# A change to a kernel

A Trainium2 kernel in raw Bass. Each change is traced through the code before it is run; then its result is given, and at the end why.

## The inputs

From the reference program:

~~~python
D_MODEL = 2048
BATCH = 1
SEQ = 512
DEPTH = 1
NORM_EPS = 1e-6
SSD_D_INNER = D_MODEL
SSD_HEAD_DIM = 64
SSD_N_HEADS = SSD_D_INNER // SSD_HEAD_DIM
SSD_D_STATE = 128
SSD_N_GROUPS = 8
SSD_CONV_WIDTH = 4
SSD_CONV_DIM = SSD_D_INNER + 2 * SSD_N_GROUPS * SSD_D_STATE
SSD_CHUNK = 128
HG_D = D_MODEL
HG_N_HEADS = 16
HG_K_DIM = HG_D // HG_N_HEADS
HG_V_DIM = HG_D // HG_N_HEADS
HG_KEY_TOTAL = HG_N_HEADS * HG_K_DIM
HG_VAL_TOTAL = HG_N_HEADS * HG_V_DIM
HG_CHUNK = 64
PEER_HEADS = 8
PEER_N_KEYS = 128
PEER_N_EXPERTS = PEER_N_KEYS * PEER_N_KEYS
PEER_TOPK = 16
PEER_D_QUERY = 256
PEER_D_HALF = PEER_D_QUERY // 2
PEER_TOKEN_BLOCK = 128
IN_SIZES = (SSD_D_INNER, SSD_CONV_DIM, SSD_N_HEADS, HG_KEY_TOTAL, HG_KEY_TOTAL, HG_VAL_TOTAL, HG_D, D_MODEL, D_MODEL)
IN_DIM = SSD_D_INNER + SSD_CONV_DIM + SSD_N_HEADS + 2 * HG_KEY_TOTAL + HG_VAL_TOTAL + HG_D + 2 * D_MODEL
kernel_name = 'hybrid_ssd_hgrn2_peer_block'
_drawn_inputs = setup_inputs
def setup_inputs(seed: int = 0) -> dict:
    key = jax.random.key(seed)
    ks = jax.random.split(key, 24)
    f32 = jnp.float32
    nrm = lambda k, shp, sc: jax.random.normal(k, shp, f32) * sc
    dt0 = jnp.exp(jax.random.uniform(ks[5], (DEPTH, SSD_N_HEADS), f32, np.log(1e-3), np.log(1e-1)))
    return {
        'x': jax.random.normal(ks[0], (BATCH, SEQ, D_MODEL), f32),
        'norm_mix_w': 1.0 + nrm(ks[1], (DEPTH, D_MODEL), 0.02),
        'w_in': nrm(ks[2], (DEPTH, D_MODEL, IN_DIM), D_MODEL ** -0.5),
        'ssd_conv_w': nrm(ks[3], (DEPTH, SSD_CONV_WIDTH, SSD_CONV_DIM), SSD_CONV_WIDTH ** -0.5),
        'ssd_conv_b': nrm(ks[4], (DEPTH, SSD_CONV_DIM), 0.02),
        'ssd_dt_bias': dt0 + jnp.log(-jnp.expm1(-dt0)),
        'ssd_a_log': jnp.log(jax.random.uniform(ks[6], (DEPTH, SSD_N_HEADS), f32, 1.0, 16.0)),
        'ssd_d': 1.0 + nrm(ks[7], (DEPTH, SSD_N_HEADS), 0.1),
        'ssd_norm_w': 1.0 + nrm(ks[8], (DEPTH, SSD_D_INNER), 0.02),
        'hg_lb': nrm(ks[9], (DEPTH + 1, HG_KEY_TOTAL), 0.1),
        'hg_norm_w': 1.0 + nrm(ks[10], (DEPTH, HG_V_DIM), 0.02),
        'w_ssd_br': nrm(ks[11], (DEPTH, SSD_D_INNER, D_MODEL), SSD_D_INNER ** -0.5),
        'w_hg_br': nrm(ks[12], (DEPTH, HG_D, D_MODEL), HG_D ** -0.5),
        'w_out': nrm(ks[13], (DEPTH, D_MODEL, D_MODEL), D_MODEL ** -0.5),
        'norm_ffn_w': 1.0 + nrm(ks[14], (DEPTH, D_MODEL), 0.02),
        'peer_w_q': nrm(ks[15], (DEPTH, D_MODEL, PEER_HEADS * PEER_D_QUERY), D_MODEL ** -0.5),
        'peer_sub_keys': nrm(ks[16], (DEPTH, PEER_HEADS, 2, PEER_N_KEYS, PEER_D_HALF), PEER_D_HALF ** -0.5),
        'peer_u': nrm(ks[17], (DEPTH, PEER_N_EXPERTS, D_MODEL), D_MODEL ** -0.5),
        'peer_v': nrm(ks[18], (DEPTH, PEER_N_EXPERTS, D_MODEL), PEER_HEADS ** -0.5),
        'final_norm_w': 1.0 + nrm(ks[19], (D_MODEL,), 0.02),
    }
def setup_inputs(seed=0):
    import zlib
    import numpy as np
    out = dict(_drawn_inputs(seed))
    spreads = {}
    factors = {'ssd_norm_w': 31.002,
     'hg_lb': 5.271,
     'hg_norm_w': 44.831,
     'final_norm_w': 24.684,
     'norm_ffn_w': 16.513}
    for name, (base, spread) in spreads.items():
        noise = np.random.default_rng([zlib.crc32(name.encode()), seed]).standard_normal(out[name].shape)
        drawn = base * np.exp(spread * noise) if base else spread * noise
        out[name] = __import__('jax').numpy.asarray(drawn.astype(out[name].dtype))
    for name, factor in factors.items():
        out[name] = (out[name] * factor).astype(out[name].dtype)
    return out
~~~

## The kernel

This version passes the check below. Parts that the changes do not touch are left out, as marked.

~~~python
from contextlib import ExitStack, contextmanager
import numpy as np
import concourse.bass as bass
from concourse import mybir
F32 = mybir.dt.float32
F32R = mybir.dt.float32r
U32 = mybir.dt.uint32
ALU = mybir.AluOpType
# ... lines 9 to 14 stand in the diff
KT = D // P
CH = 128
NC = T // CH
EPS = 1e-6
SSD_GROUPS = 8
SSD_HEADS = 32
HPG = SSD_HEADS // SSD_GROUPS
HD = 64
SSD_TILES = 6
CONV = 4
HG_HEADS = 16
HG_TILES = 4
LEVELS = 7
HALVES = [CH >> (l + 1) for l in range(LEVELS)]
PEER_HEADS = 8
KEYS = 128
# ... lines 31 to 34 left out
OWN = CH
REST = T - OWN
NEG = -3.0e38
# ... lines 38 to 41 left out
class Chain:
    def __init__(self, engine, done):
        self.engine, self.done = engine, done
        self.start, self.at, self.per, self.turn = 0, 0, 0, 0
    def after(self, ins):
        self.at += 1
        ins.then_inc(self.done, 1)
        self.engine.wait_ge(self.done, self.turn * self.per + (self.start + self.at))
    def enter(self, turn, per):
        self.start, self.at, self.per, self.turn = self.start + self.at, 0, per, turn
    def leave(self, turns):
        assert self.at == self.per, (self.at, self.per)
        self.start, self.at, self.per, self.turn = self.start + turns * self.per, 0, 0, 0
# ... lines 55 to 58 left out
        def sem(name):
            made.append(ctx.enter_context(nc.semaphore(f"{stage}_{name}")))
            return made[-1]
# ... lines 62 to 67 left out
class Ring:
    def __init__(self, nc, ctx):
        sb = lambda n, dt: ctx.enter_context(nc.sbuf_tensor(f"ring_{n}", [P, 2, D], dt))
        sem = lambda n: ctx.enter_context(nc.semaphore(f"ring_{n}"))
        self.raw, self.high, self.low = sb("raw", F32), sb("high", F32R), sb("low", F32R)
        self.landed = [sem("landed0"), sem("landed1")]
        self.high_ready, self.low_ready, self.used = sem("high_ready"), sem("low_ready"), sem("used")
        self.base = 0
def load_tile(sp, ring, slot, tile, n):
    sp.wait_ge(ring.low_ready, ring.base + n - 1)
    into = ring.raw[:, slot]
    if len(tile.shape) == 3:
        into = into.rearrange("p (a d) -> p a d", a=2)
    sp.dma_start(into, tile).then_inc(ring.landed[slot], 16)
# ... lines 82 to 87 left out
def split_high(nc, act, ring, slot, n, pair):
    act.wait_ge(ring.landed[slot], 16 * pair + (8 * ring.base + 16))
    act.wait_ge(ring.used, ring.base + n + 1)
    nc.scalar.activation(ring.high[:, slot], ring.raw[:, slot], ACT.Copy).then_inc(ring.high_ready, 1)
def split_low(nc, pool, ring, slot, n):
    pool.wait_ge(ring.high_ready, ring.base + n + 1)
    nc.gpsimd.tensor_tensor(ring.low[:, slot], ring.raw[:, slot], ring.high[:, slot].bitcast(F32),
                            ALU.subtract).then_inc(ring.low_ready, 1)
# ... lines 96 to 99 left out
def product(nc, out, high, low, x_high, x_low, steps=range(KT), tokens=slice(0, T),
            wait_piece=None):
    for k in steps:
        if wait_piece is not None and k % PIECE == 0:
            wait_piece(k // PIECE + 1)
        m = slice(k * P, (k + 1) * P)
        nc.tensor.matmul(out, high[:, m], x_high[:, k, tokens], start=(k == 0), stop=False, skip_group_check=True)
        nc.tensor.matmul(out, high[:, m], x_low[:, k, tokens], start=False, stop=False, skip_group_check=True)
        last = nc.tensor.matmul(out, low[:, m], x_high[:, k, tokens], start=False, stop=(k == KT - 1),
                                skip_group_check=True)
    return last
def norm_stage(nc, name, src, weight, work, ones, eps, load=None, split=None, store=None, ring=None,
               first_tiles=None, keep=None, mean=None):
    with ExitStack() as ctx:
        sem = ctx.enter_context(semaphores(nc, name))
        scaled_in = src if mean is None else work
        summed_before = mean is not None
        if mean is None:
            mean = ctx.enter_context(nc.psum_tensor(f"{name}_mean", [P, T], F32))
        rstd = ctx.enter_context(nc.sbuf_tensor(f"{name}_rstd", [P, T], F32))
        landed = [sem(f"landed{q}") for q in range(4)]
        squared, summed, rooted, scaled, high_done, stored, act_done = (
            sem(n) for n in ("squared", "summed", "rooted", "scaled", "high_done", "stored", "act_done"))
# ... lines 123 to 178 left out
        def _(pe):
            if ring is not None:
                nc.tensor.nop().then_inc(ring.used, 2)
            if not summed_before:
                for k in range(KT):
                    pe.wait_ge(squared, k // QUARTER + 1)
                    last = nc.tensor.matmul(mean[:], ones, work[:, k], start=(k == 0), stop=(k == KT - 1))
                last.then_inc(summed, 1)
        @block.vector
        def _(dve):
            for k in range(KT):
                if not summed_before:
                    dve.wait_ge(squared, k // QUARTER + 1)
                ins = nc.vector.tensor_scalar(scaled_in[:, k], src[:, k], weight[:, k:k + 1], None, ALU.mult)
# ... lines 193 to 199 left out
def ssd_stage(nc, dram, ring, h, const, y_out, following):
    G = SSD_GROUPS
    with ExitStack() as ctx:
        sb = lambda n, s, dt=F32: ctx.enter_context(nc.sbuf_tensor(f"sb_ssd_{n}", s, dt))
        ps = lambda n, s: ctx.enter_context(nc.psum_tensor(f"ssd_{n}", s, F32))
        sem = ctx.enter_context(semaphores(nc, "ssd"))
# ... lines 206 to 215 left out
        ones = sb("ones", [P, P], F32R)
# ... lines 217 to 226 left out
        rstd = sb("rstd", [P, T])
# ... lines 228 to 242 left out
        norm_w = sb("norm_w", [P, KT])
        acc = [ps(f"acc{i}", [P, T]) for i in range(2)]
# ... lines 245 to 251 left out
        acc_read = sem("acc_read")
        tanh_done = sem("tanh_done")
# ... lines 254 to 258 left out
        a_done = sem("a_done")
        decayed = sem("decayed")
        mixed_ready = sem("mixed_ready")
        b_done = sem("b_done")
        state_ready = sem("state_ready")
        y_read = sem("y_read")
        gated = sem("gated")
        squared = sem("squared")
        summed = sem("summed")
        rooted = sem("rooted")
# ... lines 269 to 280 left out
            def store(f):
                sp.wait_ge(y_ready, f + 1)
                for t in range(2):
                    sp.dma_start(one(y_out[ds(2 * f + t, 1)]), y_norm[:, t]).then_inc(y_stored, 16)
# ... lines 285 to 347 left out
        def _(pe):
# ... lines 349 to 360 left out
            def turn(dst, src, done):
                for c in range(NC):
                    last = nc.tensor.transpose(dst[:, c * P:(c + 1) * P], src[:, c * CH:(c + 1) * CH],
                                               const["ident"])
                last.then_inc(done, 1)
            def part_a(p, c):
                pe.wait_ge(steps_ready, NC * p + c + 1)
                pe.wait_ge(decayed, NC * p + c + 1)
                high, low = (x[:].rearrange("p h l -> p (h l)") for x in (steps_high, steps_low))
                for o, lhs in ((ps_decay, later), (ps_decay0, ones)):
                    nc.tensor.matmul(o[:], lhs[:], high, start=True, stop=False)
                    nc.tensor.matmul(o[:], lhs[:], low, start=False, stop=True)
                tok = slice(c * CH, (c + 1) * CH)
                nc.tensor.matmul(ps_turn[:, 0:CH], act_in[:, 2, tok], act_in[:, 3, tok],
                                 start=True, stop=True).then_inc(a_done, 1)
            def part_b(p, c):
# ... lines 377 to 381 left out
                for head in range(HPG):
                    part = slice(HD * (head % 2), HD * (head % 2) + HD)
                    o = ps_y[head // 2][part, c * CH:(c + 1) * CH]
                    last = nc.tensor.matmul(o, xdt[:, c, head * HD:(head + 1) * HD], mixed[:, head],
                                            start=True, stop=(c == 0), skip_group_check=True)
                    if c > 0:
                        last = nc.tensor.matmul(o, state[:, head], c_dec[:, head], start=False, stop=True,
                                                skip_group_check=True)
                if c < NC - 1:
                    last = nc.tensor.matmul(ps_state[:], b_tok[:, c], x_dec[:].rearrange("p h d -> p (h d)"),
                                            start=True, stop=True)
                last.then_inc(b_done, 1)
            def body(u, proj, comp, fin):
                p, f = u - 1, u - 2
                for s in range(SSD_TILES):
                    n = SSD_TILES * u + s
                    def half(i):
                        return product(nc, acc[s % 2][:], ring.high[:, s % 2], ring.low[:, s % 2], h[0], h[1],
                                       range(i * KT // 2, (i + 1) * KT // 2))
# ... lines 401 to 412 left out
                    if s == 1:
                        if fin:
                            pe.wait_ge(squared, f + 1)
                            pe.wait_ge(decayed, NC * f + NC + 1)
                            for t in range(2):
                                last = nc.tensor.matmul(ps_decay[:], const["ones"], y_sq[:, t],
# ... lines 419 to 440 left out
        def _(dve):
# ... lines 442 to 472 left out
            def convolve(u, s):
                src, dst = acc[s % 2], conv[:, s]
# ... lines 475 to 477 left out
                for back in range(1, CONV):
                    ins = v.scalar_tensor_tensor(dst[:, back:], src[:, :T - back], w(CONV - 1 - back),
# ... lines 480 to 495 left out
            def make_steps(p, c):
                for steps, part in ((steps_high, adt_high[:].bitcast(F32)), (steps_low, adt[:])):
                    ins = v.tensor_tensor(steps[:], const["upto"].unsqueeze(1).to_broadcast([P, HPG, CH]),
# ... lines 499 to 501 left out
            def next_state(p, c):
                dve.wait_ge(b_done, NC * p + c + 1)
                new = ps_state[:].rearrange("p (h d) -> p h d", h=HPG)
                if c == 0:
                    v.tensor_copy(state[:], new).then_inc(state_ready, 1)
                else:
                    chain.after(v.tensor_tensor(state[:], state[:],
                                                chunk_dec[:].unsqueeze(2).to_broadcast([P, HPG, HD]), ALU.mult))
                    v.tensor_tensor(state[:], state[:], new, ALU.add).then_inc(state_ready, 1)
# ... lines 511 to 523 left out
            def body(u, proj, comp, fin):
                p, f = u - 1, u - 2
                for s in range(SSD_TILES):
                    if s == 0:
                        if fin:
                            dve.wait_ge(b_done, NC * f + NC)
                            for t in range(2):
                                ins = v.scalar_tensor_tensor(y[:, t], act_in[:, t], d_col[:, ds(2 * f + t, 1)],
                                                             ps_y[t][:], ALU.mult, ALU.add)
                            ins.then_inc(y_read, 1)
# ... lines 534 to 547 left out
                    if s == 1:
                        if proj:
                            convolve(u, 1)
                            sigmoid(u, 0)
                        if comp:
                            take_x(p, 1)
                        if fin:
                            dve.wait_ge(rooted, f + 2)
                            dve.wait_ge(y_stored, 32 * f + 32)
                            for t in range(2):
                                ins = v.scalar_tensor_tensor(y_norm[:, t], y[:, t], norm_w[:, ds(2 * f + t, 1)],
                                                             rstd[:], ALU.mult, ALU.mult)
                            ins.then_inc(y_ready, 1)
                    if s == 2:
                        if comp:
                            dve.wait_ge(turned, 3 * p + 3)
                            v.tensor_copy(b_tok[:].rearrange("p c n -> p (c n)"), ps_turn[:]).then_inc(turned_read, 1)
                        if proj:
                            convolve(u, 2)
                            sigmoid(u, 1)
                        if comp:
                            mix(p, 0)
                            make_steps(p, 1)
                    if s >= 3:
                        if proj:
# ... lines 573 to 577 left out
                        if comp:
                            next_state(p, s - 3)
# ... lines 580 to 582 left out
                if proj:
                    sigmoid(u, SSD_TILES - 1)
            body(0, True, False, False)
            body(1, True, True, False)
            with dve.Fori(2, G) as u:
                chain.enter(u - 2, 4 * 3 + 4 + 2 + 1)
                body(u, True, True, True)
            chain.leave(G - 2)
            body(G, False, True, True)
            body(G + 1, False, False, True)
    ring.base += G * SSD_TILES
def hg_stage(nc, dram, ring, h, const, y_out, following):
    H = HG_HEADS
    L7, L8, LK, LQ = LEVELS, LEVELS + 1, LEVELS + 2, LEVELS + 3
    with ExitStack() as ctx:
        sb = lambda n, s, dt=F32: ctx.enter_context(nc.sbuf_tensor(f"sb_hg_{n}", s, dt))
        ps = lambda n, s: ctx.enter_context(nc.psum_tensor(f"hg_{n}", s, F32))
        sem = ctx.enter_context(semaphores(nc, "hg"))
        mask = sb("mask", [P, LEVELS + 1, CH])
        lb = sb("lb", [P, 2, KT])
# ... lines 603 to 608 stand in the diff
        v = sb("v", [P, T])
        og = sb("og", [P, T])
        sg = sb("sg", [P, T])
        b = sb("b", [P, T])
        lev = sb("lev", [P, LEVELS + 4, T])
        qe = sb("qe", [P, T])
        k_end = sb("k_end", [P, NC])
        v_tok = sb("v_tok", [P, NC, P])
        k_tok = sb("k_tok", [P, NC, P])
        masked = sb("masked", [P, LEVELS + 1, CH])
        probs = sb("probs", [P, 2, CH])
        state = sb("state", [P, P])
        o_sq = sb("o_sq", [P, T])
        rstd = sb("rstd", [P, T])
        o_norm = sb("o_norm", [P, T])
        acc = [ps(f"acc{i}", [P, T]) for i in range(2)]
        ps_lev = ps("ps_lev", [P, LEVELS + 1, CH])
        ps_o = ps("ps_o", [P, T])
        ps_state = ps("ps_state", [P, P])
        ps_v = ps("ps_v", [P, T])
        ps_k = ps("ps_k", [P, T])
# ... lines 630 to 652 stand in the diff
            sp.dma_start(lb_in[:], dram["hg_lb"]).then_inc(consts, 16)
            sp.dma_start(norm_w[:], dram["hg_norm_w"]).then_inc(o_stored, 16)
            for s in range(2, HG_TILES):
                load_tile(sp, ring, s % 2, dram["w_hg"][s], s)
# ... lines 657 to 672 stand in the diff
            split_low_all(nc, pool, ring, H * HG_TILES)
        @block.scalar
        def _(act):
            chain = Chain(act, act_done)
# ... lines 677 to 720 stand in the diff
                for c in range(NC):
                    last = nc.tensor.transpose(dst[:, c * P:(c + 1) * P], src[:, c * CH:(c + 1) * CH],
                                               const["ident"])
                last.then_inc(turned, 1)
            def part_a(p, c):
                pe.wait_ge(a_read, NC * p + c + 1)
                tok = slice(c * CH, (c + 1) * CH)
                for l in range(LEVELS):
                    nc.tensor.matmul(ps_lev[:, l], lev[:, l, tok], lev[:, l, tok], start=True, stop=True)
                nc.tensor.matmul(ps_lev[:, LEVELS], lev[:, LK, tok], lev[:, LQ, tok],
                                 start=True, stop=True).then_inc(a_done, 1)
            def part_b(p, c):
# ... lines 733 to 739 stand in the diff
                    pe.wait_ge(state_ready, (NC - 1) * p + c)
                    last = nc.tensor.matmul(ps_o[:, tok], state[:], qe[:, tok], start=False, stop=True)
# ... lines 742 to 801 stand in the diff
            dve.wait_ge(lb_step, 2)
            chain.after(vec.tensor_tensor(lb_max[:], lb_in[:, 0], lb_in[:, 1], ALU.add))
            chain.after(vec.reciprocal(lb_max[:], lb_max[:]))
            chain.after(vec.tensor_tensor(lb[:, 0], lb_in[:, 0], lb_max[:], ALU.mult))
# ... lines 806 to 830 stand in the diff
                if c > 0:
                    dve.wait_ge(probs_ready, NC * p + c)
                vec.tensor_tensor(masked[:], ps_lev[:], mask[:], ALU.mult).then_inc(a_read, 1)
                dve.wait_ge(a_read, NC * p + c + 2)
                vec.tensor_reduce(probs[:, c % 2], masked[:].rearrange("p l t -> p t l"), AX_X,
                                  ALU.add).then_inc(probs_ready, 1)
            def next_state(p, c):
                dve.wait_ge(b_done, NC * p + c + 1)
                if c == 0:
                    vec.tensor_copy(state[:], ps_state[:]).then_inc(state_ready, 1)
# ... lines 841 to 917 stand in the diff
        sb = lambda n, s, dt=F32: ctx.enter_context(nc.sbuf_tensor(f"sb_{name}_{n}", s, dt))
        ps = lambda n, s: ctx.enter_context(nc.psum_tensor(f"{name}_{n}", s, F32))
        sem = ctx.enter_context(semaphores(nc, name))
        y_raw = sb("y_raw", [P, 2, PIECE, T])
        y_high = sb("y_high", [P, KT, T], F32R)
        y_low = sb("y_low", [P, KT, T], F32R)
        half_tanh = sb("half_tanh", [P, T])
        gate = sb("gate", [P, T])
        mixed = sb("mixed", [P, T])
        before = sb("before", [P, T])
        acc = [ps(f"acc{i}", [P, T]) for i in range(2)]
# ... lines 929 to 935 left out
        def _(sp):
# ... lines 937 to 941 left out
            def rest(n, load):
                if load:
                    for s in range(2):
                        load_tile(sp, ring, s, one(w[ds(2 * n + 2 + s, 1)]), 2 * n + 2 + s)
# ... lines 946 to 948 left out
                sp.dma_start(one(dst[ds(n, 1)]), mixed[:]).then_inc(stored, 16)
            with sp.Fori(0, KT - 1) as n:
# ... lines 951 to 958 left out
        def _(act):
            split_high(nc, act, ring, 1, 1, 0)
            for i in range(KT // PIECE):
                act.wait_ge(y_landed[i % 2], 16 * (i // 2) + 16)
                nc.scalar.activation(y_high[:, i * PIECE:(i + 1) * PIECE], y_raw[:, i % 2],
                                     ACT.Copy).then_inc(y_high_ready, 1)
            def body(n):
                act.wait_ge(ring.used, ring.base + 2 * n + 3)
                act.wait_ge(gate_ready, n + 1)
                nc.scalar.activation(half_tanh[:], acc[0][:], ACT.Tanh, scale=0.5).then_inc(gate_tanh, 1)
                split_high(nc, act, ring, 0, 2 * n + 2, n + 1)
            with act.Fori(0, KT - 1) as n:
                body(n)
                split_high(nc, act, ring, 1, 2 * n + 3, n + 1)
            body(KT - 1)
        @block.tensor
        def _(pe):
            def body(n, first):
                pe.wait_ge(ring.low_ready, ring.base + 2 * n + 1)
                if not first:
                    pe.wait_ge(gate_tanh, n)
                product(nc, acc[0][:], ring.high[:, 0], ring.low[:, 0], h[0], h[1]).then_inc(ring.used, 1)
                pe.wait_ge(ring.low_ready, ring.base + 2 * n + 2)
                if not first:
                    pe.wait_ge(mixed_ready, n)
                product(nc, acc[1][:], ring.high[:, 1], ring.low[:, 1], y_high, y_low,
                        wait_piece=(lambda i: pe.wait_ge(y_low_ready, i)) if first else None).then_inc(ring.used, 1)
# ... lines 986 to 989 left out
        def _(dve):
            chain = Chain(dve, vec_done)
            nc.vector.nop().then_inc(gate_ready, 1)
            for i in range(KT // PIECE):
                dve.wait_ge(y_high_ready, i + 1)
                piece = slice(i * PIECE, (i + 1) * PIECE)
                nc.vector.tensor_tensor(y_low[:, piece], y_raw[:, i % 2], y_high[:, piece].bitcast(F32),
                                        ALU.subtract).then_inc(y_low_ready, 1)
            def body(n, first):
                dve.wait_ge(gate_tanh, n + 1)
                if not first:
                    dve.wait_ge(mixed_ready, n)
                nc.vector.tensor_scalar(gate[:], half_tanh[:], 1.0, 0.5, ALU.add, ALU.mult).then_inc(gate_ready, 1)
                dve.wait_ge(gate_ready, n + 2)
                dve.wait_ge(ring.used, ring.base + 2 * n + 4)
                if not first:
                    dve.wait_ge(stored, 16 * n)
                product_done = nc.vector.tensor_tensor(mixed[:], acc[1][:], gate[:], ALU.mult)
                if prior is None:
                    product_done.then_inc(mixed_ready, 1)
                else:
                    chain.after(product_done)
                    dve.wait_ge(before_landed, 16 * n + 16)
                    nc.vector.tensor_tensor(mixed[:], mixed[:], before[:], ALU.add).then_inc(mixed_ready, 1)
# ... lines 1014 to 1018 left out
def out_stage(nc, dram, ring, m, mix, x_mid, mean, ones, following):
    with ExitStack() as ctx:
        sb = lambda n, s, dt=F32: ctx.enter_context(nc.sbuf_tensor(f"sb_out_{n}", s, dt))
        sem = ctx.enter_context(semaphores(nc, "out"))
        raw = sb("raw_mix", [P, 2, PIECE, T])
        m_high, m_low = m
        acc = [ctx.enter_context(nc.psum_tensor(f"out_acc{i}", [P, T], F32)) for i in range(2)]
# ... lines 1026 to 1029 left out
        squared = sem("squared")
        summed = sem("summed")
# ... lines 1032 to 1105 left out
def route_stage(nc, dram, ring, h, const, scratch, row_of, weight, following):
    with ExitStack() as ctx:
        sb = lambda n, s, dt=F32: ctx.enter_context(nc.sbuf_tensor(f"sb_rt_{n}", s, dt))
        ps = lambda n, s: ctx.enter_context(nc.psum_tensor(f"rt_{n}", s, F32))
        sem = ctx.enter_context(semaphores(nc, "rt"))
# ... lines 1111 to 1163 left out
        acc = [ps(f"acc{i}", [P, T]) for i in range(2)]
        ps_score = [ps(f"score{i}", [P, NC, KEYS]) for i in range(2)]
        ps_gate = [ps(f"gate{i}", [P, T]) for i in range(BANKS)]
        acc_read = sem("acc_read")
# ... lines 1168 to 1170 left out
        exp_in, exp_done, gates_ready, turned, vec_done = (
            sem(n) for n in ("exp_in", "exp_done", "gates_ready", "turned", "vec_done"))
        hot_ready = sem("hot_ready")
        made = sem("made")
        taken = sem("taken")
# ... lines 1176 to 1193 left out
            def store(n, key, s):
                sp.wait_ge(acc_read, n + 3)
                sp.dma_start(one(scratch["gelu"][ds(key, 1)]), gelu[:, s]).then_inc(gelu_stored[s], 16)
# ... lines 1197 to 1216 left out
            def turn(i, loads=2):
                for s in range(2):
                    if s < loads:
                        load_keys(2 * i + (FIRST + 3 + s), 2 * i + (BEFORE + 3 + s), 1 - s)
                    store(2 * i + (FIRST + s), 2 * i + (BEFORE + s), s)
# ... lines 1222 to 1256 left out
            def next_high(n, pair, s):
                split_high(nc, act, ring, 1 - s, n + 1, pair + s)
# ... lines 1259 to 1447 left out
def output_stage(nc, dram, ring, x_mid, const, scratch, row_of, weight):
    with ExitStack() as ctx:
        sb = lambda n, s, dt=F32: ctx.enter_context(nc.sbuf_tensor(f"sb_op_{n}", s, dt))
        sem = ctx.enter_context(semaphores(nc, "op"))
# ... lines 1452 to 1462 left out
        ps_out = [ctx.enter_context(nc.psum_tensor(f"op_out{i}", [P, T], F32)) for i in range(OUTS)]
# ... lines 1464 to 1471 left out
        summed = sem("summed")
# ... lines 1473 to 1605 left out
def peer_front(nc, dram, ring, h, const, vecs, mix, scratch, row_of, weight):
    with ExitStack() as tmp:
        x_mid = tmp.enter_context(nc.sbuf_tensor("x_mid_front", [P, KT, T], F32))
        mean = tmp.enter_context(nc.psum_tensor("mean_of_squares", [P, T], F32))
        out_stage(nc, dram, ring, h, mix, x_mid, mean, const["ones"], dram["w_query"])
        work = tmp.enter_context(nc.sbuf_tensor("ffn_work", [P, KT, T], F32))
# ... lines 1612 to 1615 left out
def peer_back(nc, dram, ring, const, vecs, scratch, row_of, weight, out):
    with ExitStack() as ctx:
        x_mid = ctx.enter_context(nc.sbuf_tensor("x_mid_back", [P, KT, T], F32))
        output_stage(nc, dram, ring, x_mid, const, scratch, row_of, weight)
        work = ctx.enter_context(nc.sbuf_tensor("final_work", [P, KT, T], F32))
# ... lines 1621 to 1635 left out
    dram = {n: nc.dram_tensor(n, s, F32, kind="ExternalInput").ap() for n, s in SHAPES.items()}
# ... lines 1637 to 1644 left out
        sb = lambda n, s, dt=F32: ctx.enter_context(nc.sbuf_tensor(n, s, dt))
        const, eps, vecs = load_constants(nc, ctx, dram)
# ... lines 1647 to 1651 left out
                h = [products.enter_context(nc.sbuf_tensor(f"h_{n}", [P, KT, T], F32R)) for n in ("high", "low")]
# ... lines 1653 to 1664 left out
    sb = lambda n, s: ctx.enter_context(nc.sbuf_tensor(n, s, F32))
    shared = {n: sb(f"c_{n}", SHAPES[n]) for n in ("ident", "ones", "later", "upto", "norm_mix_w",
                                                   "norm_ffn_w", "final_norm_w")}
    eps = sb("c_eps", [P, 1])
# ... lines 1669 to 1678 left out
    const = {n: shared[n][:] for n in ("ident", "ones", "later", "upto")}
# ... lines 1680 to 1734 left out
~~~

## The check

Each version is built for the chip and then run in the instruction-level simulator with its race detector on. The run must end, and the outputs must be finite and agree with the reference within bounds. A version can fail by a data race, a semaphore race, a deadlock, NaN or inf, wrong values, a read of memory that it has not written, or a refusal by the build. The simulator fills memory that was never written with NaN and refuses most reads of bytes that still belong to an earlier tile.

## Change 1, to the kernel above

~~~diff
--- before.py
+++ after.py
@@ -9,6 +9,7 @@
 ACT = mybir.ActivationFunctionType
 AX_X = mybir.AxisListType.X
 EXP_LN_SET = "natural_log_exp_and_others"
+EXP_TANH_SET = "exp_and_others"
 P = 128
 T = 512
 D = 2048
@@ -603,6 +604,7 @@
         lb_in = sb("lb_in", [P, 2, KT])
         lb_max = sb("lb_max", [P, KT])
         norm_w = sb("norm_w", [P, 1])
+        eps4 = sb("eps4", [P, 1])
         f = sb("f", [P, T])
         k = sb("k", [P, T])
         q = sb("q", [P, T])
@@ -630,23 +632,26 @@
         consts = sem("consts")
         lb_step = sem("lb_step")
         acc_read = sem("acc_read")
-        f_exp, q_exp, g_exp, f_ready, f_log, b_ready = (
-            sem(n) for n in ("f_exp", "q_exp", "g_exp", "f_ready", "f_log", "b_ready"))
+        f_exp, q_tanh, g_tanh, f_ready, f_log, b_ready = (
+            sem(n) for n in ("f_exp", "q_tanh", "g_tanh", "f_ready", "f_log", "b_ready"))
         turned = sem("turned")
         turned_read = sem("turned_read")
         lev_diff = sem("lev_diff")
         lev_exp = sem("lev_exp")
         lev_ready = sem("lev_ready")
+        k_end_ready = sem("k_end_ready")
         a_done = sem("a_done")
         a_read = sem("a_read")
         probs_ready = sem("probs_ready")
         b_done = sem("b_done")
         state_ready = sem("state_ready")
         squared, summed, rooted = sem("squared"), sem("summed"), sem("rooted")
+        o_weighed = sem("o_weighed")
         o_ready = sem("o_ready")
         o_stored = sem("o_stored")
         act_done, vec_done = sem("act_done"), sem("vec_done")
         block = ctx.enter_context(nc.Block())
+        FIRST_EXP = 5
         @block.sync
         def _(sp):
             sp.dma_start(mask[:], dram["level_mask"]).then_inc(consts, 16)
@@ -657,16 +662,17 @@
             def store(p):
                 sp.wait_ge(o_ready, p + 2)
                 sp.dma_start(one(y_out[ds(p, 1)]), o_norm[:]).then_inc(o_stored, 16)
-            for s in range(HG_TILES):
-                load_tile(sp, ring, s % 2, dram["w_hg"][HG_TILES + s], HG_TILES + s)
-            with sp.Fori(2, H) as u:
+            for n in range(HG_TILES, 3 * HG_TILES):
+                load_tile(sp, ring, n % 2, dram["w_hg"][n], n)
+            with sp.Fori(3, H) as u:
                 for s in range(HG_TILES):
                     n = HG_TILES * u + s
                     load_tile(sp, ring, s % 2, one(dram["w_hg"][ds(n, 1)]), n)
-                store(u - 2)
+                    if s == 1:
+                        store(u - 3)
             load_ahead(sp, ring, H * HG_TILES, following)
-            store(H - 2)
-            store(H - 1)
+            for p in range(H - 3, H):
+                store(p)
             sp.wait_ge(o_stored, 16 + 16 * H)
         @block.gpsimd
         def _(pool):
@@ -677,44 +683,54 @@
             nc.scalar.preload_act_table_set(EXP_LN_SET)
             act.wait_ge(lb_step, 1)
             nc.scalar.activation(lb_in[:], lb_in[:], ACT.Exp).then_inc(lb_step, 1)
-            def body(u, proj, comp):
-                p = u - 1
-                for s in range(HG_TILES):
+            def body(u, proj, comp, fin):
+                p, e = u - 1, u - 2
+                def next_high(s):
                     n = HG_TILES * u + s
-                    if proj:
-                        split_high(nc, act, ring, (s + 1) % 2, n + 1, 2 * u + (s + 1) // 2)
-                    if s == 0 and proj:
-                        act.wait_ge(ring.used, ring.base + n + 3)
-                        act.wait_ge(lev_ready, u + 1)
-                        nc.scalar.activation(f[:], acc[0][:], ACT.Exp, scale=-1.0).then_inc(f_exp, 1)
-                        act.wait_ge(f_ready, u + 1)
-                        nc.scalar.activation(b[:], f[:], ACT.Ln).then_inc(f_log, 1)
-                    if s == 1 and proj:
-                        act.wait_ge(ring.used, ring.base + n + 3)
-                        nc.scalar.activation(sg[:], acc[1][:], ACT.Exp, scale=-1.0).then_inc(q_exp, 1)
-                    if s == 2:
-                        if proj:
-                            act.wait_ge(lev_diff, u + 1)
-                            nc.scalar.activation(lev[:, 0:LK], lev[:, 0:LK], ACT.Exp).then_inc(lev_exp, 1)
-                        if comp:
-                            act.wait_ge(b_done, NC * p + NC)
-                            nc.scalar.activation(o_sq[:], ps_o[:], ACT.Square).then_inc(squared, 1)
-                    if s == 3:
-                        if comp:
-                            act.wait_ge(summed, p + 1)
-                            chain.after(nc.scalar.activation(rstd[:], ps_k[:], ACT.Ln, bias=const["eps"],
-                                                             scale=1.0 / P))
-                            nc.scalar.activation(rstd[:], rstd[:], ACT.Exp, scale=-0.5).then_inc(rooted, 1)
-                        if proj:
-                            act.wait_ge(ring.used, ring.base + n + 3)
-                            act.wait_ge(acc_read, HG_TILES * u + 4)
-                            nc.scalar.activation(sg[:], acc[1][:], ACT.Exp, scale=-1.0).then_inc(g_exp, 1)
-            body(0, True, False)
-            with act.Fori(1, H) as u:
-                chain.enter(u - 1, 1)
-                body(u, True, True)
-            chain.leave(H - 1)
-            body(H, False, True)
+                    split_high(nc, act, ring, (s + 1) % 2, n + 1, 2 * u + (s + 1) // 2)
+                nc.scalar.preload_act_table_set(EXP_LN_SET)
+                if proj:
+                    next_high(0)
+                if fin:
+                    act.wait_ge(summed, e + 1)
+                    chain.after(nc.scalar.activation(rstd[:], ps_k[:], ACT.Ln, bias=eps4[:], scale=1.0 / P))
+                    nc.scalar.activation(ps_k[:], rstd[:], ACT.Exp, scale=-0.5).then_inc(rooted, 1)
+                if proj:
+                    act.wait_ge(ring.used, ring.base + HG_TILES * u + 3)
+                    act.wait_ge(lev_ready, u + 1)
+                    nc.scalar.activation(f[:], acc[0][:], ACT.Exp, scale=-1.0).then_inc(f_exp, 1)
+                    next_high(1)
+                    act.wait_ge(f_ready, u + 1)
+                    nc.scalar.activation(b[:], f[:], ACT.Ln).then_inc(f_log, 1)
+                    nc.scalar.preload_act_table_set(EXP_TANH_SET)
+                    act.wait_ge(ring.used, ring.base + HG_TILES * u + 4)
+                    nc.scalar.activation(sg[:], acc[1][:], ACT.Tanh, scale=0.5).then_inc(q_tanh, 1)
+                    next_high(2)
+                    act.wait_ge(lev_diff, 2 * u + 1)
+                    nc.scalar.activation(lev[:, 0:FIRST_EXP], lev[:, 0:FIRST_EXP], ACT.Exp).then_inc(lev_exp, 1)
+                    act.wait_ge(lev_diff, 2 * u + 2)
+                    nc.scalar.activation(lev[:, FIRST_EXP:LK], lev[:, FIRST_EXP:LK], ACT.Exp).then_inc(lev_exp, 1)
+                    act.wait_ge(lev_exp, 2 * u + 2)
+                    if comp:
+                        act.wait_ge(state_ready, (NC - 1) * p + (NC - 1))
+                    nc.scalar.activation(k_end[:], lev[:, L7].rearrange("p (c t) -> p c t", c=NC)[:, :, CH - 1],
+                                         ACT.Copy).then_inc(k_end_ready, 1)
+                if comp:
+                    act.wait_ge(b_done, NC * p + NC)
+                    nc.scalar.activation(o_sq[:], ps_o[:], ACT.Square).then_inc(squared, 1)
+                if proj:
+                    next_high(3)
+                    act.wait_ge(ring.used, ring.base + HG_TILES * u + 6)
+                    act.wait_ge(acc_read, HG_TILES * u + 4)
+                    nc.scalar.activation(sg[:], acc[1][:], ACT.Tanh, scale=0.5).then_inc(g_tanh, 1)
+            body(0, True, False, False)
+            body(1, True, True, False)
+            with act.Fori(2, H) as u:
+                chain.enter(u - 2, 1)
+                body(u, True, True, True)
+            chain.leave(H - 2)
+            body(H, False, True, True)
+            body(H + 1, False, False, True)
         @block.tensor
         def _(pe):
             def turn(dst, src):
@@ -733,7 +749,7 @@
                 tok = slice(c * CH, (c + 1) * CH)
                 pe.wait_ge(probs_ready, NC * p + c + 1)
                 if c == 0:
-                    pe.wait_ge(o_ready, p + 1)
+                    pe.wait_ge(o_weighed, p + 1)
                     pe.wait_ge(turned_read, 2 * p + 2)
                 last = nc.tensor.matmul(ps_o[:, tok], v_tok[:, c], probs[:, c % 2], start=True, stop=(c == 0))
                 if c > 0:
@@ -742,60 +758,68 @@
                 if c < NC - 1:
                     last = nc.tensor.matmul(ps_state[:], k_tok[:, c], v_tok[:, c], start=True, stop=True)
                 last.then_inc(b_done, 1)
-            def body(u, proj, comp):
-                p = u - 1
-                for s in range(HG_TILES):
+            def body(u, proj, comp, fin):
+                p, e = u - 1, u - 2
+                def half(s, i):
                     n = HG_TILES * u + s
-                    def half(i):
-                        if not proj:
-                            return
-                        if i == 0:
-                            pe.wait_ge(ring.low_ready, ring.base + n + 1)
-                            pe.wait_ge(acc_read, n + 1)
-                        last = product(nc, acc[s % 2][:], ring.high[:, s % 2], ring.low[:, s % 2], h[0], h[1],
-                                       range(i * KT // 2, (i + 1) * KT // 2))
-                        if i == 1:
-                            last.then_inc(ring.used, 1)
-                    half(0)
-                    if comp:
-                        if s == 0:
-                            pe.wait_ge(lev_ready, p + 2)
-                            turn(ps_v, v)
-                            pe.wait_ge(rooted, p + 1)
-                            turn(ps_k, lev[:, L8])
-                            part_a(p, 0)
-                        if s == 1:
-                            part_b(p, 0)
-                            part_a(p, 2)
-                        if s == 2:
-                            part_b(p, 2)
-                        if s == 3:
-                            pe.wait_ge(squared, p + 1)
-                            nc.tensor.matmul(ps_k[:], const["ones"], o_sq[:], start=True, stop=True).then_inc(summed, 1)
-                    half(1)
-                    if comp:
-                        if s == 0:
-                            part_a(p, 1)
-                        if s == 1:
-                            part_b(p, 1)
-                            part_a(p, 3)
-                        if s == 2:
-                            part_b(p, 3)
-            body(0, True, False)
-            with pe.Fori(1, H) as u:
-                body(u, True, True)
-            body(H, False, True)
+                    if not proj:
+                        return
+                    if i == 0:
+                        pe.wait_ge(ring.low_ready, ring.base + n + 1)
+                        pe.wait_ge(acc_read, n + 1)
+                    last = product(nc, acc[s % 2][:], ring.high[:, s % 2], ring.low[:, s % 2], h[0], h[1],
+                                   range(i * KT // 2, (i + 1) * KT // 2))
+                    if i == 1:
+                        last.then_inc(ring.used, 1)
+                half(0, 0)
+                if fin:
+                    pe.wait_ge(squared, e + 1)
+                    nc.tensor.matmul(ps_k[:], const["ones"], o_sq[:], start=True, stop=True).then_inc(summed, 1)
+                if comp:
+                    pe.wait_ge(lev_ready, p + 2)
+                    pe.wait_ge(acc_read, HG_TILES * p + 5)
+                    turn(ps_v, v)
+                    part_a(p, 0)
+                half(0, 1)
+                if comp:
+                    pe.wait_ge(o_ready, p + 1)
+                    turn(ps_k, lev[:, L8])
+                    part_a(p, 1)
+                half(1, 0)
+                if comp:
+                    part_b(p, 0)
+                    part_a(p, 2)
+                half(1, 1)
+                if comp:
+                    part_b(p, 1)
+                    part_a(p, 3)
+                half(2, 0)
+                if comp:
+                    part_b(p, 2)
+                half(2, 1)
+                if comp:
+                    part_b(p, 3)
+                half(3, 0)
+                half(3, 1)
+            body(0, True, False, False)
+            body(1, True, True, False)
+            with pe.Fori(2, H) as u:
+                body(u, True, True, True)
+            body(H, False, True, True)
+            body(H + 1, False, False, True)
         @block.vector
         def _(dve):
             chain = Chain(dve, vec_done)
             vec = nc.vector
             vec.nop().then_inc(acc_read, 2)
             vec.nop().then_inc(a_read, 1)
+            vec.nop().then_inc(o_weighed, 1)
             vec.nop().then_inc(o_ready, 1)
-            vec.nop().then_inc(rooted, 1)
             vec.nop().then_inc(lev_ready, 1)
+            vec.memset(eps4[:], 4.0 * EPS)
             dve.wait_ge(consts, 32)
             dve.wait_ge(o_stored, 16)
+            chain.after(vec.tensor_scalar(norm_w[:], norm_w[:], 0.5, None, ALU.mult))
             chain.after(vec.tensor_tensor(lb_max[:], lb_in[:, 0], lb_in[:, 1], ALU.max))
             vec.tensor_tensor(lb_in[:], lb_in[:], lb_max[:].unsqueeze(1).to_broadcast([P, 2, KT]),
                               ALU.subtract).then_inc(lb_step, 1)
@@ -806,25 +830,23 @@
             chain.after(vec.tensor_scalar(lb[:, 1], lb[:, 0], -1.0, 1.0, ALU.mult, ALU.add))
             def take_f(u):
                 dve.wait_ge(f_exp, u + 1)
-                ins = vec.tensor_scalar(sg[:], f[:], 1.0, None, ALU.add)
-                ins.then_inc(acc_read, 1)
+                vec.tensor_scalar(sg[:], f[:], 1.0, None, ALU.add).then_inc(acc_read, 1)
                 dve.wait_ge(acc_read, HG_TILES * u + 3)
                 chain.after(vec.reciprocal(sg[:], sg[:]))
                 vec.tensor_scalar(f[:], sg[:], lb[:, 1, ds(u, 1)], lb[:, 0, ds(u, 1)],
                                   ALU.mult, ALU.add).then_inc(f_ready, 1)
                 dve.wait_ge(f_ready, u + 1)
                 chain.after(vec.tensor_scalar(k[:], f[:], -1.0, 1.0, ALU.mult, ALU.add))
+            def sum_logs(u):
                 dve.wait_ge(f_log, u + 1)
                 for c in range(NC):
                     tok = slice(c * CH, (c + 1) * CH)
                     ins = vec.tensor_tensor_scan(b[:, tok], const["ones"][:, 0:CH], b[:, tok], 0.0,
                                                  ALU.mult, ALU.add)
                 ins.then_inc(b_ready, 1)
-            def swish(dst, src, exp_done, value, taken):
-                dve.wait_ge(exp_done, value)
-                chain.after(vec.tensor_scalar(sg[:], sg[:], 1.0, None, ALU.add))
-                chain.after(vec.reciprocal(sg[:], sg[:]))
-                vec.tensor_tensor(dst[:], src[:], sg[:], ALU.mult).then_inc(acc_read, 1)
+            def twice_swish(dst, src, tanh_done, value, taken):
+                dve.wait_ge(tanh_done, value)
+                vec.scalar_tensor_tensor(dst[:], sg[:], 1.0, src[:], ALU.add, ALU.mult).then_inc(acc_read, 1)
                 dve.wait_ge(acc_read, taken)
             def take_probs(p, c):
                 dve.wait_ge(a_done, NC * p + c + 1)
@@ -841,77 +863,92 @@
                 else:
                     vec.scalar_tensor_tensor(state[:], state[:], k_end[:, c:c + 1], ps_state[:],
                                              ALU.mult, ALU.add).then_inc(state_ready, 1)
-            def exponents(u, p, comp):
+            halves = lambda x, w: x.rearrange("p (n a w) -> p n a w", a=2, w=w)
+            def exponents(u):
                 dve.wait_ge(b_ready, u + 1)
                 for l, w in enumerate(HALVES):
-                    if l == 3 and comp:
-                        next_state(p, 2)
-                    halves = lambda x: x.rearrange("p (n a w) -> p n a w", a=2, w=w)
-                    src, dst = halves(b[:]), halves(lev[:, l])
-                    n = T // (2 * w)
-                    ref = src[:, :, 0, w - 1:w].to_broadcast([P, n, w])
+                    src, dst = halves(b[:], w), halves(lev[:, l], w)
+                    ref = src[:, :, 0, w - 1:w].to_broadcast([P, T // (2 * w), w])
                     vec.tensor_tensor(dst[:, :, 1, :], src[:, :, 1, :], ref, ALU.subtract)
-                    vec.tensor_tensor(dst[:, :, 0, :], ref, src[:, :, 0, :], ALU.subtract)
+                    ins = vec.tensor_tensor(dst[:, :, 0, :], ref, src[:, :, 0, :], ALU.subtract)
+                    if l == FIRST_EXP - 1:
+                        ins.then_inc(lev_diff, 1)
                 vec.tensor_copy(lev[:, L7], b[:])
                 chunks = lambda x: x.rearrange("p (c t) -> p c t", c=NC)
                 vec.tensor_tensor(chunks(lev[:, L8]), chunks(b[:])[:, :, CH - 1:CH].to_broadcast([P, NC, CH]),
                                   chunks(b[:]), ALU.subtract).then_inc(lev_diff, 1)
             def weigh(u, p, comp):
-                dve.wait_ge(lev_exp, u + 1)
                 for l, w in enumerate(HALVES):
-                    halves = lambda x: x.rearrange("p (n a w) -> p n a w", a=2, w=w)
-                    dst = halves(lev[:, l])
-                    vec.tensor_tensor(dst[:, :, 1, :], dst[:, :, 1, :], halves(q[:])[:, :, 1, :], ALU.mult)
-                    vec.tensor_tensor(dst[:, :, 0, :], dst[:, :, 0, :], halves(k[:])[:, :, 0, :], ALU.mult)
+                    if l == 0:
+                        dve.wait_ge(lev_exp, 2 * u + 1)
+                    if l == FIRST_EXP:
+                        dve.wait_ge(lev_exp, 2 * u + 2)
+                    dst = halves(lev[:, l], w)
+                    vec.tensor_tensor(dst[:, :, 1, :], dst[:, :, 1, :], halves(q[:], w)[:, :, 1, :], ALU.mult)
+                    vec.tensor_tensor(dst[:, :, 0, :], dst[:, :, 0, :], halves(k[:], w)[:, :, 0, :], ALU.mult)
                 vec.tensor_copy(lev[:, LK], k[:])
                 vec.tensor_copy(lev[:, LQ], q[:])
                 if comp:
                     dve.wait_ge(b_done, NC * p + NC)
                 vec.tensor_tensor(qe[:], lev[:, L7], q[:], ALU.mult)
-                vec.tensor_copy(k_end[:], lev[:, L7].rearrange("p (c t) -> p c t", c=NC)[:, :, CH - 1])
+                dve.wait_ge(k_end_ready, u + 1)
                 vec.tensor_tensor(lev[:, L8], lev[:, L8], k[:], ALU.mult).then_inc(lev_ready, 1)
                 dve.wait_ge(lev_ready, u + 2)
-            def body(u, proj, comp):
-                p = u - 1
+            def body(u, proj, comp, fin):
+                p, e = u - 1, u - 2
                 n = HG_TILES * u
                 if comp:
                     dve.wait_ge(turned, 2 * p + 1)
                     vec.tensor_copy(v_tok[:].rearrange("p c v -> p (c v)"), ps_v[:]).then_inc(turned_read, 1)
+                if fin:
+                    dve.wait_ge(rooted, e + 1)
+                    dve.wait_ge(o_weighed, e + 2)
+                    vec.tensor_tensor(o_norm[:], o_norm[:], ps_k[:], ALU.mult).then_inc(o_ready, 1)
+                if comp:
+                    take_probs(p, 0)
+                if proj:
+                    take_f(u)
+                if comp:
                     dve.wait_ge(turned, 2 * p + 2)
                     vec.tensor_copy(k_tok[:].rearrange("p c v -> p (c v)"), ps_k[:]).then_inc(turned_read, 1)
-                    take_probs(p, 0)
                     take_probs(p, 1)
                 if proj:
-                    take_f(u)
+                    sum_logs(u)
                 if comp:
                     next_state(p, 0)
                     take_probs(p, 2)
                     next_state(p, 1)
+                if proj:
+                    twice_swish(q, acc[1], q_tanh, u + 1, n + 4)
+                    if comp:
+                        dve.wait_ge(a_done, NC * p + NC)
+                    exponents(u)
+                if comp:
                     take_probs(p, 3)
-                if proj:
-                    swish(q, acc[1], q_exp, u + 1, n + 4)
-                    exponents(u, p, comp)
-                    dve.wait_ge(ring.used, ring.base + n + 5)
-                    vec.tensor_copy(v[:], acc[0][:]).then_inc(acc_read, 1)
-                if comp and not proj:
                     next_state(p, 2)
                 if proj:
                     weigh(u, p, comp)
+                    dve.wait_ge(ring.used, ring.base + n + 5)
+                    vec.tensor_copy(v[:], acc[0][:]).then_inc(acc_read, 1)
+                    dve.wait_ge(acc_read, n + 5)
                 if comp:
-                    dve.wait_ge(rooted, p + 2)
+                    dve.wait_ge(squared, p + 1)
                     dve.wait_ge(o_stored, 16 * p + 16)
-                    chain.after(vec.scalar_tensor_tensor(o_norm[:], ps_o[:], norm_w[:, 0:1], rstd[:],
-                                                         ALU.mult, ALU.mult))
-                    vec.tensor_tensor(o_norm[:], o_norm[:], og[:], ALU.mult).then_inc(o_ready, 1)
-                    dve.wait_ge(o_ready, p + 2)
+                    if fin:
+                        dve.wait_ge(o_ready, e + 2)
+                    vec.scalar_tensor_tensor(o_norm[:], ps_o[:], norm_w[:, 0:1], og[:],
+                                             ALU.mult, ALU.mult).then_inc(o_weighed, 1)
+                    dve.wait_ge(o_weighed, p + 2)
                 if proj:
-                    swish(og, acc[1], g_exp, u + 1, n + 6)
-            body(0, True, False)
-            with dve.Fori(1, H) as u:
-                chain.enter(u - 1, 2 + 2 + 1 + 2)
-                body(u, True, True)
-            chain.leave(H - 1)
-            body(H, False, True)
+                    twice_swish(og, acc[1], g_tanh, u + 1, n + 6)
+            body(0, True, False, False)
+            body(1, True, True, False)
+            with dve.Fori(2, H) as u:
+                chain.enter(u - 2, 2)
+                body(u, True, True, True)
+            chain.leave(H - 2)
+            body(H, False, True, True)
+            body(H + 1, False, False, True)
     ring.base += H * HG_TILES
 def mix_stage(nc, name, w, ring, h, y_src, prior, dst, following):
     with ExitStack() as ctx:
~~~

### Trace

1. Hunks in order.
- A name `EXP_TANH_SET = "exp_and_others"`.
- `eps4` [P,1] in SBUF.
- Semaphores: `q_tanh` and `g_tanh` replace the exp ones, `k_end_ready` and `o_weighed` are new, and `FIRST_EXP = 5`.
- SP: eight tiles before the loop, `Fori(3, H)`, `store(u - 3)` at s == 1, three stores after.
- ACT: body with `fin`, a reciprocal root written to `ps_k`, Tanh into `sg`, `lev` exponentials in two parts, `k_end` moved to ACT.
- PE: ones product moved to the next turn; `o_weighed`, `o_ready` and `acc_read` waits.
- DVE: seeds, `eps4`, halved `norm_w`, `twice_swish`, split `exponents`/`weigh`, `o_norm` in two steps, new order, chain of 2.

2. Arithmetic. Is the doubling balanced? `(tanh(x/2)+1)*x` is twice swish. A doubled `q` enters every level's upper half, `LQ` and `qe`, so `ps_o` is doubled. The mean square is four times as large, and `bias=eps4` holds 4*EPS, so the root is exactly doubled and the ratio is unchanged. `og` is doubled and `norm_w` is halved. The values agree.

3. `eps4` has its writer in `vec.memset(eps4[:], 4.0 * EPS)`, ahead of the DVE instruction that raises `lb_step`; ACT waits `lb_step >= 1` first. `norm_w` has landed at `o_stored >= 16`, and its scaling is chained.

4. Chains. The DVE body calls `chain.after` twice, both in `take_f`; `next_state` and `twice_swish` call none. `enter(u - 2, 2)` and `leave(H - 2)` fit. ACT has one call per `fin` turn, none in turns 0 and 1, then one each in turns H and H+1. Fits.

5. `acc_read`: seed 2, then 4u+3 (f), 4u+4 (q), 4u+5 (v), 4u+6 (og). At u=1 these are 7, 8, 9, 10. PE waits 4u+1..4u+4 for its four tiles: 5 is v of turn 0, 6 is og of turn 0, 7 is f, 8 is q. `used` starts two ahead, so tile n gives n+3; the ACT waits 4u+3, 4u+4, 4u+6 and the DVE wait n+5 name tiles 0, 1, 3 and 2.

6. `sg`. Could Tanh overwrite `sg` while `take_f` uses it? ACT has passed `f_ready >= u + 1`, incremented by the last reader. The second Tanh waits `acc_read >= 4u+4`, incremented by the q product. The next `take_f` follows the og product, which waited `g_tanh`. Every reuse is ordered.

7. `ps_k`, middle turn u=5, p=4, e=3. PE's ones product overwrites the bank after `turned_read >= 2*3+2`, met in turn 4, so the `k_tok` copy is over. ACT reads at `summed >= 4`, chains, writes `ps_k` (fp32) and raises `rooted` to 4. DVE waits `rooted >= 4` and `o_weighed >= 5`, multiplies, and raises `o_ready` to 5. PE waits `o_ready >= 5` before transposing into `ps_k`. One engine at a time. The removed `rooted` seed matches the wait e+1. At u=1 the seed of `o_ready` meets p+1 = 1.

8. `ps_o` and `o_sq`. DVE's weighing waits `squared >= p + 1`, so ACT's read has ended. PE's next write waits `o_weighed >= p + 1`: seed for p=0, then the weighing of p-1. `o_sq` is rewritten only after ACT met `summed >= e + 1` in the same turn; at u=1 there is no earlier reader.

9. `lev`. `exponents(u)` now overwrites while PE may read p's data. The transpose of `L8` is over at `turned >= 2*p + 2`, and all four `part_a` at `a_done >= NC*p + NC`. Does that wait close a cycle with `take_probs(p, 3)`, which comes later? `part_a(p, 3)` needs `a_read >= 4p+4`, and `take_probs(p, 2)` gives 4p+4, before the wait. It also stands behind `part_b(p, 1)`, which needs `probs_ready` 4p+2 and `state_ready` 3p+1, both earlier on DVE. No cycle.

10. Halves of `lev`: levels 0..4 signal 2u+1, the rest up to `L8` signal 2u+2; ACT's ranges 0:5 and 5:9 are disjoint from what DVE writes meanwhile. `weigh` waits 2u+1 at level 0 and 2u+2 at level 5. `LK` and `LQ` lie outside both.

11. `k_end`. ACT writes it after `lev_exp >= 2u+2` and `state_ready >= 3p+3`; the last reader is `next_state(p, 2)`, placed before `weigh`, which needs `part_b(p, 2)` after half(2, 0). That half needs tile 4u+2, split by `next_high(1)` before the f_ready wait. DVE waits `k_end_ready >= u+1`, which orders both the next turn's readers and the overwrite of `L7`.

12. `next_high(3)` follows the Square, which waits `b_done` 4p+4. `part_b(p, 3)` stands before half(3, 0), and tile 4u+3 was split by `next_high(2)`. It needs `probs_ready` 4p+4 and `state_ready` 3p+3, which DVE gives before `weigh`. The ring advances.

13. Probs, tokens, `v`. `take_probs(p, 2)` follows `b_done` 4p+1; `take_probs(p, 3)` follows 4p+2; slots 0 and 1 of the next turn follow `b_done` 4p+4 in `weigh`, and so do `v_tok` and `k_tok`. In turn H the wait of `weigh(H-1)` covers them. The `v` copy follows `turned >= 2p+1`, and PE reads `v` only at `acc_read >= 4p+5`. `qe` is written after `b_done` 4p+4 and before `lev_ready`, for which PE waits.

14. Stores. In turn u DVE waits `o_stored >= 16p+16`, thus store(u-2), issued by SP after tiles 4u+4 and 4u+5. The latter load waits `low_ready` 4u+4, tile 4u+3, split in turn u without the weighing. For u=2: store(0) after tile 13, which needs `low_ready` 12. At u=15 store(13) follows `load_ahead`, whose body is left out; by the same counts it needs tile 63. At u=16 p=15 waits for store(14), whose `o_ready` 16 comes early in turn 16. Turn 17 gives `o_ready` 17 for store(15). Each store waits for the preceding one through `o_norm`, so increments from two stores cannot mix.

15. Tables. By the Trainium skill's ScalarE page `exp_and_others` holds exp and tanh, with cheap functions as filler; the Ln set is restored at each body's start, before any Ln. Square's membership there is not spelled out, though the compiler pass loads what an activation needs. `k_end` and `eps4` operands are SBUF; `scalar_tensor_tensor` for q has a single PSUM input, as the PSUM page requires.

16. Weighing. No fault was found in order, counts, values or legality. The riskiest new access is ACT's write to `ps_k` between PE's product and PE's transpose; `pe.wait_ge(o_ready, p + 1)` closes it. The residual risk lies in the table preload inside the loop and the unseen `load_ahead`. The forecast is that the version will pass.

Verdict before the run: it passes the check (chance of passing: 88 in 100).

### Result

The version passed the check. It also gave the right result on a Trainium2 chip.

## Why change 1 passed

A near version failed with a data race:

~~~text
PsumBankConflict: PSUM bank conflict (core 0): DVE READ(hg_ps_o) and the earlier Activation READ(hg_ps_o) both use PSUM bank 4, partitions 0-31, and nothing orders them: the earlier instruction is Activation instruction #235 and engine DVE is only synchronized with Activation instructions through #234.
Prior Instruction I-2974 : ACT Activation wait:S[hg_b_done]>=4 out=[dt.float32@sb_hg_o_sq_set:[[512, 128], [1, 512]]] in=[dt.float32@hg_ps_o_set:[[512, 128], [1, 512]], 0, 1, 0] func=ActivationFunctionType.Square  update:S[hg_squared]++1
[cut]
~~~

From that version to this one:

~~~diff
--- before.py
+++ after.py
@@ -778,4 +778,5 @@
                 if comp:
                     pe.wait_ge(lev_ready, p + 2)
+                    pe.wait_ge(acc_read, HG_TILES * p + 5)
                     turn(ps_v, v)
                     part_a(p, 0)
@@ -932,5 +933,5 @@
                     dve.wait_ge(acc_read, n + 5)
                 if comp:
-                    dve.wait_ge(b_done, NC * p + NC)
+                    dve.wait_ge(squared, p + 1)
                     dve.wait_ge(o_stored, 16 * p + 16)
                     if fin:
~~~

`ps_o` is where it could most easily have broken. ACT squares it after `act.wait_ge(b_done, NC * p + NC)`, and DVE weighs the same bank into `o_norm`. In the near version DVE waited for `dve.wait_ge(b_done, NC * p + NC)` where the passing version waits for `squared`. That frees both engines on the same PE increment. The other DVE waits before the read (among them `k_end_ready`, `o_stored`, and `o_ready` when `fin` holds) do not follow this Square either, so nothing puts one read after the other. Its message shows this for p=0: the ACT Square I-2974 waits `S[hg_b_done]>=4`, while DVE is synchronized only through ACT #234, one short of #235. The DVE instruction is cut from the message. It is likely the `scalar_tensor_tensor` into `o_norm`, the only DVE read of `ps_o` in the stage.

The deciding rule is in the message and the PSUM page: two engines must not use one bank and quadrant at once, reads against reads included. The new `dve.wait_ge(squared, p + 1)` is met only by the Square's own increment. At p=0 it needs 1, which the first Square gives. It still covers `b_done`, because that Square waited for it.

The other added wait, `pe.wait_ge(acc_read, HG_TILES * p + 5)`, guards `v`, which is now copied after `lev_ready`. `half(0, 0)` waits for the same value while `proj` holds, so the wait adds order only in turn H. Its absence was not reported by the run shown.

The trace in hindsight. The forecast was right. Step 8 decided it: it names `squared >= p + 1` as what ends ACT's read of `ps_o` before DVE's, which is exactly the line the near version lacked. Step 16 ranks `ps_k` as the riskiest access; the near run shows `ps_o` breaking, but step 8 had closed that one. Step 13 also closes `v` with `acc_read >= 4p+5`. Step 14 rests on the left-out body of `load_ahead`, and step 15 on the table membership of Square. The simulator pass and the correct chip result settle both doubts for this version.

To carry over. When a change moves a PSUM read to another point or engine, check that each pair of engines reading the bank has a wait on the other's completion; a shared wait on the PE that filled it orders neither against the other.
